# A change to a kernel

A Trainium2 kernel in raw Bass. Each change is traced through the code before it is run; then its result is given, and at the end why.

## The inputs

From the reference program:

~~~python
D_MODEL = 2048
BATCH = 1
SEQ = 256
DEPTH = 2
N_A_LAYERS = DEPTH // 2
N_B_LAYERS = DEPTH - N_A_LAYERS
Q_BLOCK = 128
ROPE_THETA = 10000.0
NORM_EPS = 1e-6
MLA_HEADS = 12
MLA_NOPE_DIM = 128
MLA_ROPE_DIM = 64
MLA_V_DIM = 128
Q_LORA_RANK = 512
KV_LORA_RANK = 512
DIFF_HEADS = 6
DIFF_HEAD_DIM = 128
DIFF_V_DIM = 2 * DIFF_HEAD_DIM
MEM_TOKENS = 256
MEM_HEADS = 4
MEM_HEAD_DIM = 128
D_FF = 5632
CONV_WIDTH = 3
A_IN_WIDTH = Q_LORA_RANK + KV_LORA_RANK + MLA_ROPE_DIM + MEM_HEADS * MEM_HEAD_DIM
B_IN_WIDTH = DIFF_HEADS * 2 * DIFF_HEAD_DIM + MEM_HEADS * MEM_HEAD_DIM
A_OUT_WIDTH = MLA_HEADS * MLA_V_DIM + MEM_HEADS * MEM_HEAD_DIM
B_OUT_WIDTH = DIFF_HEADS * DIFF_V_DIM + MEM_HEADS * MEM_HEAD_DIM
SHARED_KV_WIDTH = DIFF_HEADS * (2 * DIFF_HEAD_DIM + DIFF_V_DIM)
kernel_name = 'hybrid_mla_diffattn_yoco_convffn'
~~~

The reference program's inputs, by name, type and shape:

~~~text
x: float32 [1, 256, 2048]
mem: float32 [1, 256, 2048]
positions: int32 [1, 256]
a_attn_norm_pre: float32 [1, 2048]
a_w_in: float32 [1, 2048, 1600]
a_q_norm: float32 [1, 512]
a_w_uq: float32 [1, 512, 2304]
a_kv_norm: float32 [1, 512]
a_w_ukv: float32 [1, 512, 3072]
a_mem_norm: float32 [1, 2048]
a_w_mem_kv: float32 [1, 2048, 1024]
a_w_o: float32 [1, 2048, 2048]
a_attn_norm_post: float32 [1, 2048]
shared_kv_norm: float32 [2048]
shared_w_kv: float32 [2048, 3072]
b_attn_norm_pre: float32 [1, 2048]
b_w_in: float32 [1, 2048, 2048]
b_lambda_q1: float32 [1, 128]
b_lambda_k1: float32 [1, 128]
b_lambda_q2: float32 [1, 128]
b_lambda_k2: float32 [1, 128]
b_subln: float32 [1, 256]
b_mem_norm: float32 [1, 2048]
b_w_mem_kv: float32 [1, 2048, 1024]
b_w_o: float32 [1, 2048, 2048]
b_attn_norm_post: float32 [1, 2048]
ffn_norm_pre: float32 [2, 2048]
ffn_w_in: float32 [2, 2048, 11264]
ffn_conv_w: float32 [2, 3, 11264]
ffn_conv_b: float32 [2, 11264]
ffn_w_out: float32 [2, 5632, 2048]
ffn_norm_post: float32 [2, 2048]
~~~

## The kernel

This version passes the check below. Parts that the changes do not touch are left out, as marked.

~~~python
import math
from contextlib import ExitStack
import numpy as np
import concourse.bass as bass
from concourse import mybir
P = 128
F32 = mybir.dt.float32
F32R = mybir.dt.float32r
BF16 = mybir.dt.bfloat16
I32 = mybir.dt.int32
ALU = mybir.AluOpType
ACT = mybir.ActivationFunctionType
AX = mybir.AxisListType.X
S = 256
M = 256
TT = S // P
D = 2048
KC = D // P
AH, NOPE, RD = 12, 128, 64
LORA = 512
BH, HD, VD = 6, 128, 256
MH = 4
F = 5632
FC = F // P
EPS = 1e-6
LAMBDA_INIT = 0.8 - 0.6 * math.exp(-0.3)
THETA = 10000.0
SCALE_A = float(NOPE + RD) ** -0.5
# ... lines 29 to 34 stand in the diff
LSTEPS = LORA // P // 2
FSTEPS = FC // 2
FJ = F // 512
MEMA, MEMA_T = 0, 0
MEMB, MEMB_T = MEMA + 2 * DSTEPS, MEMA_T + 2
QLAT, QLAT_T = MEMB + 2 * DSTEPS, MEMB_T + 2
KVLAT, KVLAT_T = QLAT + DSTEPS, QLAT_T + 1
KVW = LORA + RD
QMEM, QMEM_T = KVLAT + KC, KVLAT_T + 1
UQ, UQ_T = QMEM + DSTEPS, QMEM_T + 1
UKV, UKV_T = UQ + 6 * LSTEPS, UQ_T + 6
OA, OA_T = UKV + 6 * LSTEPS, UKV_T + 6
IN0, IN0_T = OA + 4 * DSTEPS, OA_T + 4
OUT0, OUT0_T = IN0 + 2 * FJ * DSTEPS, IN0_T + 2 * FJ
SKV, SKV_T = OUT0 + 4 * FSTEPS, OUT0_T + 4
BQ, BQ_T = SKV + BH * DSTEPS, SKV_T + BH
OB, OB_T = BQ + 4 * DSTEPS, BQ_T + 4
IN1, IN1_T = OB + 4 * DSTEPS, OB_T + 4
OUT1, OUT1_T = IN1 + 2 * FJ * DSTEPS, IN1_T + 2 * FJ
STEPS, TILES = OUT1 + 4 * FSTEPS, OUT1_T + 4
# ... lines 55 to 58 left out
GAIN_ROWS = {}
# ... lines 60 to 62 left out
    GAIN_ROWS[_name] = _row
# ... lines 64 to 71 left out
SUB_BANKS = (4, 5, 2 - 2 * (OB_T % 2), 3 - 2 * (OB_T % 2), 6, 7)
def groups_before(phase, kind=None):
    return sum(n for k, n in GROUPS[:phase] if kind in (None, k))
def val(const, per, i):
    return const if i is None else i * per + const
def program(nc, x_in, mem_in, positions, inv_freq, w, vec, out):
    with ExitStack() as ctx:
        sem = lambda name: ctx.enter_context(nc.semaphore(name))
# ... lines 80 to 82 left out
        KB = 1024
        X0, XT0, RING0, KVB0, H0, M0 = 0, 16 * KB, 48 * KB, 96 * KB, 104 * KB, 192 * KB
        x = at("x", [P, TT, D], F32, X0)
        xT_hi = at("xT_hi", [P, KC, S], F32R, XT0)
        xT_lo = at("xT_lo", [P, KC, S], F32R, XT0 + 16 * KB)
# ... lines 88 to 90 left out
        y_f = at("y_f", [P, TT, D], F32, XT0)
        gain_f = at("gain_f", [P, D], F32, XT0 + 16 * KB)
# ... lines 93 to 96 left out
        mTb_hi = at("mTb_hi", [P, KC, M], F32R, H0 + 32 * KB)
        mTb_lo = at("mTb_lo", [P, KC, M], F32R, H0 + 48 * KB)
# ... lines 99 to 104 left out
        turns = at("turns", [P, 2, TT, 96], F32, KVB0 + KB)
# ... lines 106 to 129 left out
        y_o = at("y_o", [P, TT, D], F32, H0 + 24 * KB)
# ... lines 131 to 138 left out
        diag = at("diag", [P, TT, P], F32, m + 1024)
# ... lines 140 to 144 left out
        ssp = at("ssp", [P, 2, 8], F32, m + 4224)
        nrm = at("nrm", [P, 8], F32, m + 4288)
        osum = at("osum", [P, 3, 12], F32, m + 4320)
        neglam = at("neglam", [P, 4], F32, m + 4480)
        eps = at("eps", [P, 1], F32, m + 4512)
# ... lines 150 to 152 left out
        ps = ctx.enter_context(nc.psum_tensor("ps", [P, 8, 512], F32))
        w_landed = [sem(f"w_landed{k}") for k in range(R)]
# ... lines 155 to 157 left out
        x_landed = [sem(f"x_landed{t}") for t in range(TT)]
        gain_landed = sem("gain_landed")
        out_stored = sem("out_stored")
# ... lines 161 to 166 stand in the diff
        pool_step = sem("pool_step")
        tr_ready = sem("tr_ready")
        tr_copied = sem("tr_copied")
        tr_hi = sem("tr_hi")
        tr_lo = sem("tr_lo")
        sq_ready = sem("sq_ready")
        sq_dve = sem("sq_dve")
        ss_ready = sem("ss_ready")
        std_ready = sem("std_ready")
        diag_ready = sem("diag_ready")
        x_piece = sem("x_piece")
# ... lines 178 to 263 left out
        def _(pool):
# ... lines 265 to 275 left out
            nc.gpsimd.memset(eps[:, :], EPS).then_inc(consts_ready, 1)
# ... lines 277 to 279 left out
            pool.dma_start(gain_o[:, :], vec["a_post"].partition_broadcast(P))\
                .then_inc(gain_landed, 16)
            for k, (name, dst, step) in enumerate((("ffn_post0", gain_f, OUT0),
                                                   ("b_post", gain_o, OUT0),
                                                   ("ffn_post1", gain_f, OUT1))):
                if dst is gain_f:
                    pool.wait_ge(step_used, step)
                else:
                    pool.wait_ge(step_used, SKV)
                pool.dma_start(dst[:, :], vec[name].partition_broadcast(P)).then_inc(gain_landed, 16)
        @blk.tensor
        def _(pe):
            def release(tile_no, per=0, i=None):
                if tile_no >= 2:
# ... lines 294 to 304 stand in the diff
                    slot = (s0 + k) % R
                    for c in range(chunks):
                        wh = w_hi[:, slot, c * width:(c + 1) * width]
                        wl = w_lo[:, slot, c * width:(c + 1) * width]
# ... lines 309 to 315 stand in the diff
                            last = n_ch == steps * chunks - 1
                            a_hi, a_lo = xhi[:, ch, tok], xlo[:, ch, tok]
                            pairs = [(a_hi, cols(wh)), (a_hi, cols(wl)), (a_lo, cols(wh))]
                            if mode == "T":
                                pairs = [(b, a) for a, b in (pairs[0], pairs[2], pairs[1])]
# ... lines 321 to 327 stand in the diff
            every = slice(0, S)
            tok_t = [slice(0, P), slice(P, S)]
            def n_parts(width=512):
                return [("N", t, 0, width, tok_t[t], whole(width)) for t in range(TT)]
# ... lines 332 to 334 left out
            def kv_parts():
                ks = [("T", 0, 256 * h, 256, every,
                       (lambda a, h=h: a[:, 256 * h:256 * h + P])) for h in range(2)]
                pick = lambda a: a.rearrange("p (h n) -> p h n", h=2)[:, :, P:2 * P]
                return ks + [("N", 1, 256 * t, 256, tok_t[t], pick) for t in range(TT)]
# ... lines 340 to 344 left out
            done = {"C": 0, "N": 0}
            items_done = [0]
            def phase_free():
                if done["N"]:
                    pe.wait_ge(tr_lo, done["N"])
                if done["C"]:
# ... lines 351 to 364 stand in the diff
                for g in range(chunks // 2):
                    if g >= 4:
                        pe.wait_ge(tr_lo, done["N"] + g - 3)
                    norm_group(src, g, diag)
# ... lines 369 to 377 stand in the diff
                done["N"] += DSTEPS
            def rope_transpose(bank, blocks, rope_no):
                pe.wait_ge(rope_ready, rope_no)
                for k, src in enumerate(blocks):
                    mm = nc.tensor.transpose(ps[:, bank, P * k:P * (k + 1)], src, ident[:, :])
                mm.then_inc(tr_ready, 1)
                done["C"] += 1
            rot = scratch[:, 0].rearrange("p a b -> p (a b)")
            def attend(items, km, vm, first_item):
                phase_free()
                pe.wait_ge(pair_act, pair_count[0])
                pe.wait_ge(pair_dve, pair_count[0])
                t0 = first_item
                def scores(t):
                    kind, h = items[t]
                    lag = 2 if is_b else 4
                    if t >= lag:
                        pe.wait_ge(e_ready, t0 + t - lag + 1)
                    if kind == "mem":
                        b = 2 * (t % 2) if is_b else t % 4
                        for q in range(TT):
                            mm = nc.tensor.matmul(ps[:, b, 256 * q:256 * q + M],
                                                  qm[:, h, q * P:(q + 1) * P], km[:, h, :],
                                                  start=q == 0, stop=True, skip_group_check=True)
                    else:
                        for j in range(2 if kind == "diff" else 1):
                            b = 2 * (t % 2) + j if is_b else t % 4
                            for q in range(TT):
                                dst = ps[:, b, P * q:P * q + (q + 1) * P]
# ... lines 407 to 438 left out
                def outputs(t):
# ... lines 440 to 454 left out
                    else:
# ... lines 456 to 459 left out
                        mm = nc.tensor.matmul(dst[:, VD:2 * VD], p[:, 2 * P:3 * P], v_b[:, 1, h, :],
# ... lines 461 to 465 left out
                lead = 2 if is_b else 3
# ... lines 467 to 479 left out
            nc.tensor.transpose(ps[:, 4, 0:N_GAIN], gain_rows[0:N_GAIN, :],
                                ident[0:N_GAIN, 0:N_GAIN]).then_inc(tr_ready, 1)
            for layer in range(2):
                for k in range(4):
                    mm = nc.tensor.transpose(ps[:, 5 + layer, 88 * k:88 * (k + 1)],
                                             conv_rows[:, layer, k, :], ident[0:2 * FC, 0:2 * FC])
                mm.then_inc(tr_ready, 1)
# ... lines 487 to 497 stand in the diff
            norm_transpose(lat[:, 0], 4, 3)
            product(QMEM, DSTEPS, QMEM_T, xT_hi, xT_lo, t_parts())
            norm_transpose(lat[:, 1], 4, 4, diag_kv)
            rope_transpose(6, [rot[:, P * t:P * (t + 1)] for t in range(TT)], 1)
            qpe_blocks = [rot[:, P * t:P * (t + 1)] for t in range(TT)]
            for j in range(6):
# ... lines 504 to 506 left out
                else:
                    if j >= 3:
                        pe.wait_ge(tr_copied, groups_before(T_QPE, "C") + j - 2)
                    rope_transpose(4 + (j - 1) % 2, qpe_blocks, 1 + j)
            for j in range(6):
                product(UKV + j * LSTEPS, LSTEPS, UKV_T + j, latk_hi, latk_lo, kv_parts())
                if j == 0:
                    pe.wait_ge(tr_copied, groups_before(T_QPE, "C") + 4)
                    rope_transpose(5, qpe_blocks, 7)
            pe.wait_ge(tr_lo, done["N"])
            pair_count[0] = OA_T
            attend(ITEMS_A, kmT_a, vm_a, 0)
            def wide_product(s0, t0, steps, xhi, xlo, late=(), first_chunk=0):
                with pe.Fori(0, 2) as i:
# ... lines 521 to 527 stand in the diff
                norm_product(x, diag_no, s_in, DSTEPS, t_in, xT_hi, xT_lo, t_parts())
                with pe.Fori(0, FJ - 1) as i:
                    for j in (1, 2):
                        tiles(j, per=2 * DSTEPS, i=i, per_t=2)
                tiles(2 * FJ - 1)
                h_count[0] += FJ
                pe.wait_ge(h_lo, h_count[0] - 1)
                wide_product(s_out, t_out, FSTEPS, hT_hi, hT_lo, [(FSTEPS - 2, h_lo, h_count[0])])
            h_count = [0]
            pe.wait_ge(o_lo, items_done[0] - 2)
            wide_product(OA, OA_T, DSTEPS, xT_hi, xT_lo, [(DSTEPS - 1, o_lo, items_done[0])])
            ffn(IN0, IN0_T, OUT0, OUT0_T, 5)
            kb_blocks = [rot[:, 512 * t + P * g:512 * t + P * (g + 1)]
                         for g in range(2) for t in range(TT)]
# ... lines 542 to 548 stand in the diff
                    pe.wait_ge(tr_copied, c0 + j - 2)
                rope_transpose(4 + (j - 1) % 2, kb_blocks, 7 + j)
# ... lines 551 to 568 left out
            base_n = done["N"]
            for h in range(BH):
# ... lines 571 to 573 left out
                for c in range(2):
                    for t in range(TT):
                        o0 = 256 * c + P * t
                        mm = nc.tensor.transpose(ps[:, SUB_BANKS[h], o0:o0 + P],
                                                 o_nat[:, h, t, P * c:P * (c + 1)], ident[:, :])
                mm.then_inc(tr_ready, 1)
# ... lines 580 to 586 stand in the diff
            act.dma_start(conv_rows[:, :, :, :].rearrange("c l j p -> c (l j p)"), vec["conv"])\
                .then_inc(small_landed, 16)
# ... lines 589 to 591 left out
            for t in range(TT):
                act.dma_start(pos_i[:, t:t + 1],
# ... lines 594 to 600 stand in the diff
                    width = KVW
                if i is None and UQ <= s < UKV:
                    width = 2 * 384
                act.wait_ge(w_landed[s % R], val(16 * (s // R + 1), 16 * per // R, i))
                if s >= R:
                    act.wait_ge(step_used, val(s - R + 1, per, i))
                nc.scalar.activation(w_hi[:, s % R, 0:width], w_raw[:, s % R, 0:width], ACT.Copy)\
                    .then_inc(hi_ready, 1)
            def splits_to(s):
# ... lines 610 to 620 stand in the diff
                for k, (src, col) in enumerate(pieces):
                    a = nc.scalar.activation(unused(2 * k, src.free_size()), src, ACT.Square,
# ... lines 623 to 629 stand in the diff
                    for g0, hi in targets:
                        for c in range(2):
                            ch = 2 * g + c
# ... lines 633 to 639 stand in the diff
                act.wait_ge(tr_ready, count["tr"])
                nc.scalar.activation(dst, ps[:, bank, 0:dst.free_size()], ACT.Copy)\
                    .then_inc(tr_copied, 1)
            act.wait_ge(consts_ready, 4)
            act.wait_ge(mem_landed[0], 16)
            squares([(mem[:, 0, :], ssp[:, 0, 0:1])])
# ... lines 646 to 652 stand in the diff
                act.wait_ge(step_used, s_end)
                nc.scalar.activation(kT[:, heads, :].rearrange("p h s -> p (h s)"),
                                     ps[:, 2 * (t % 2), :], ACT.Copy).then_inc(pair_act, 1)
            splits_to(MEMA + DSTEPS + AHEAD)
# ... lines 657 to 660 left out
            act.wait_ge(lam_prod, 1)
            nc.scalar.activation(neglam[:, 2:4], neglam[:, 0:2], ACT.Exp).then_inc(lam_exp, 1)
# ... lines 663 to 674 stand in the diff
                act.wait_ge(step_used, s_end)
                pr = 2 * (t % 2)
                nc.scalar.activation(lat[:, k, 0, :], ps[:, pr, :], ACT.Copy).then_inc(pair_act, 1)
# ... lines 678 to 684 stand in the diff
                act.wait_ge(step_used, s_end)
                pr = 2 * (t % 2)
                nc.scalar.activation(rawv[:, :, 0:width], ps[:, pr:pr + 2, 0:width], ACT.Copy)\
                    .then_inc(pair_act, 1)
# ... lines 689 to 698 left out
            act.wait_ge(step_used, UQ)
            nc.scalar.activation(qmT_a[:, 0:2, :].rearrange("p h s -> p (h s)"),
                                 ps[:, 2 * (QMEM_T % 2), :], ACT.Copy).then_inc(pair_act, 1)
            split_transposes(4, [(GAIN_ROWS["kv_norm"], latk_hi)])
            copy_transposed(kpT[:, :], 6)
            for j in range(6):
# ... lines 705 to 707 left out
                act.wait_ge(step_used, UQ + (j + 1) * LSTEPS)
                pr = 2 * ((UQ_T + j) % 2)
# ... lines 710 to 717 left out
            def attend(items, first_item, scale):
# ... lines 719 to 743 left out
                def output(t):
                    kind, h = items[t]
                    act.wait_ge(o_ready, t0 + t + 1)
                    src = ps[:, 6 + t % 2, :]
                    if kind == "diff":
                        for q in range(TT):
                            a = nc.scalar.activation(
                                unused(2 * (t % 2) + q, VD), src[:, VD * q:VD * (q + 1)], ACT.Square,
                                accum_out=osum[:, 0, 2 * h + q:2 * h + q + 1])
                        a.then_inc(o_hi, 1)
                    else:
                        ch = h if kind == "mla" else 12 + h
                        nc.scalar.activation(xT_hi[:, ch, :], src[:, 0:S], ACT.Copy).then_inc(o_hi, 1)
                for t in range(len(items) + 2):
# ... lines 758 to 763 left out
                    if is_b and t == len(items) - 1:
                        act.wait_ge(o_hi, t0 + BH)
                        nc.scalar.activation(osum[:, 1, :], osum[:, 0, :], ACT.Sqrt, bias=eps[:, :],
# ... lines 767 to 809 stand in the diff
                    act.wait_ge(step_used, val(s_in + (j + 1) * DSTEPS, 2 * DSTEPS, i))
                    for m4 in range(4):
                        ch = i * 4 + (m4 + j * FC)
                        a = nc.scalar.activation(
# ... lines 814 to 816 left out
                            bias=conv[:, layer, 3, bass.ds(ch, 1)])
                    a.then_inc(pair_act, 1)
                def gate(i):
                    act.wait_ge(pair_dve, val(t_in + 1, 2, i))
                    nc.scalar.activation(scratch[:, 0], scratch[:, 0],
                                         ACT.Gelu_apprx_tanh).then_inc(gate_ready, 1)
                def hi_half(i):
                    act.wait_ge(h_ready, val(g_count + 1, 1, i))
                    nc.scalar.activation(hT_hi[:, bass.ds(i * 4, 4), :], scratch[:, 1],
                                         ACT.Copy).then_inc(h_hi, 1)
                with act.Fori(0, FJ) as i:
                    for j in range(2):
                        for k in range(DSTEPS):
# ... lines 830 to 834 left out
                                gate(i)
                            if ahead == 6 and j == 1:
# ... lines 837 to 848 stand in the diff
                if j:
                    copy_transposed(kT_b[:, 2 * j - 2:2 * j, :].rearrange("p h s -> p (h s)"),
                                    4 + (j - 1) % 2)
                raw_epilogue(SKV_T + j, 256, SKV + (j + 1) * DSTEPS)
# ... lines 853 to 862 left out
            act.wait_ge(step_used, OB)
            nc.scalar.activation(qmT_b[:, 0:2, :].rearrange("p h s -> p (h s)"),
                                 ps[:, 2 * ((BQ_T + 3) % 2), :], ACT.Copy).then_inc(pair_act, 1)
# ... lines 866 to 868 left out
            for h in range(BH):
                count["tr"] += 1
                act.wait_ge(tr_ready, count["tr"])
                for c in range(2):
                    g0 = GAIN_ROWS["subln"] + c
                    a = nc.scalar.activation(xT_hi[:, 2 * h + c, :],
# ... lines 875 to 885 stand in the diff
            def link(ins, base=0):
                linked[0] += 1
# ... lines 888 to 894 stand in the diff
                    width = KVW
                if i is None and UQ <= s < UKV:
                    width = 2 * 384
                dve.wait_ge(hi_ready, val(s + 1, per, i))
                nc.vector.tensor_tensor(w_lo[:, s % R, 0:width], w_raw[:, s % R, 0:width],
                                        w_hi[:, s % R, 0:width].bitcast(F32), ALU.subtract)\
                    .then_inc(lo_ready, 1)
            def splits_to(s):
# ... lines 903 to 916 stand in the diff
            def norm(parts, dst=diag):
                count["sq"] += 1
                dve.wait_ge(sq_ready, count["sq"])
# ... lines 920 to 926 stand in the diff
                    for g0, hi, lo in targets:
                        for c in range(2):
                            ch = 2 * g + c
                            d = nc.vector.scalar_tensor_tensor(
                                out=lo[:, ch, :], in0=ps[:, 4 + g % 4, 256 * c:256 * c + S],
# ... lines 932 to 938 stand in the diff
                link(nc.vector.tensor_copy(pos_f[:, :], pos_i[:, :]))
                for t in range(TT):
                    d = nc.vector.tensor_scalar(angle[:, t, :], freq[:, :], pos_f[:, t:t + 1], None,
                                                ALU.mult)
# ... lines 943 to 966 left out
            nc.vector.tensor_tensor_reduce(
                out=squared, in0=mem[:, 1, :], in1=mem[:, 1, :], scale=1.0, scalar=0.0,
                op0=ALU.mult, op1=ALU.add, accum_out=ssp[:, 1, 0:1]).then_inc(sq_dve, 1)
# ... lines 970 to 978 left out
            def v_epilogue(t, v, heads, s_end):
                dve.wait_ge(step_used, s_end)
                nc.vector.tensor_copy(v[:, :, heads, :].rearrange("p t h n -> p t (h n)"),
                                      ps[:, 2 * (t % 2) + 1, :].rearrange("p (t n) -> p t n", t=2))\
                    .then_inc(pair_dve, 1)
            splits_to(MEMA + DSTEPS + AHEAD)
            angles_and_lambda()
            v_epilogue(MEMA_T, vm_a, slice(0, 2), MEMA + DSTEPS)
            dve.wait_ge(lam_exp, 1)
            link(nc.vector.tensor_tensor(neglam[:, 0:1], neglam[:, 3:4], neglam[:, 2:3], ALU.subtract))
            link(nc.vector.tensor_scalar_add(neglam[:, 0:1], neglam[:, 0:1], -LAMBDA_INIT))
# ... lines 990 to 998 stand in the diff
            tmp = scratch[:, 1].rearrange("p a b -> p (a b)")
            def rotate(semaphore, value, row, width, c0, half, twice=False):
                dve.wait_ge(semaphore, value)
                v4 = lambda a: a[:, 0:TT * row].rearrange("p (t n) -> p t n", t=TT)[:, :, 0:width]\
                    .rearrange("p t (g d) -> p t g d", d=2 * half)
                xr, tr = v4(raw), v4(tmp)
# ... lines 1005 to 1010 left out
                if not twice:
                    d.then_inc(pair_dve, 1)
# ... lines 1013 to 1043 left out
            def attend(items, first_item, scale):
# ... lines 1045 to 1086 left out
                def output(t):
                    kind, h = items[t]
                    dve.wait_ge(o_hi, t0 + t + 1)
                    src = ps[:, 6 + t % 2, :]
# ... lines 1091 to 1098 left out
                for t in range(len(items) + 3):
# ... lines 1100 to 1105 left out
                    if is_b and t >= len(items):
                        if t == len(items):
                            dve.wait_ge(ostd_ready, 1)
                            link(nc.vector.reciprocal(osum[:, 2, :], osum[:, 1, :]))
                        for h in range(2 * (t - len(items)), 2 * (t - len(items)) + 2):
                            rstd = osum[:, 2, 2 * h:2 * h + 2].unsqueeze(2)
                            nc.vector.tensor_tensor(o_nat[:, h], o_nat[:, h],
# ... lines 1113 to 1155 stand in the diff
                def other_taps(i, j):
                    dve.wait_ge(pair_act, val(t_in + j + 1, 2, i))
                    for shift in (1, 2):
# ... lines 1159 to 1168 left out
                    d.then_inc(pair_dve, 1)
                def gate_times_value(i):
                    dve.wait_ge(pair_dve, val(t_in + 2, 2, i))
                    dve.wait_ge(gate_ready, val(g_count + 1, 1, i))
                    nc.vector.tensor_tensor(scratch[:, 1], scratch[:, 0], scratch[:, 1], ALU.mult)\
                        .then_inc(h_ready, 1)
                def lo_half(i):
                    dve.wait_ge(h_hi, val(g_count + 1, 1, i))
# ... lines 1177 to 1188 left out
                            if ahead == 7 and j == 1:
                                lo_half(i)
                assert linked[0] - before == 2
# ... lines 1192 to 1204 stand in the diff
                splits_to(SKV + (j + 1) * DSTEPS + AHEAD)
                dve.wait_ge(pair_act, SKV_T + j + 1)
                pr = 2 * ((SKV_T + j) % 2)
# ... lines 1208 to 1213 left out
            dve.wait_ge(step_used, OB)
            nc.vector.tensor_copy(qmT_b[:, 2:4, :].rearrange("p h s -> p (h s)"),
                                  ps[:, 2 * ((BQ_T + 3) % 2) + 1, :]).then_inc(pair_dve, 1)
            attend(ITEMS_B, len(ITEMS_A), SCALE_B)
            for h in range(BH):
                count["N"] += 1
                dve.wait_ge(tr_hi, count["N"])
                for c in range(2):
                    g0 = GAIN_ROWS["subln"] + c
                    d = nc.vector.scalar_tensor_tensor(
                        out=xT_lo[:, 2 * h + c, :], in0=ps[:, SUB_BANKS[h], 256 * c:256 * c + S],
                        scalar=gcol[:, g0:g0 + 1], in1=xT_hi[:, 2 * h + c, :].bitcast(F32),
# ... lines 1226 to 1237 stand in the diff
        "b_lambda_k2", "b_subln", "b_mem_norm", "b_w_mem_kv", "b_w_o", "b_attn_norm_post",
        "ffn_norm_pre", "ffn_w_in", "ffn_conv_w", "ffn_conv_b", "ffn_w_out", "ffn_norm_post"]
# ... lines 1240 to 1283 left out
~~~

## The check

Each version is built for the chip and then run in the instruction-level simulator with its race detector on. The run must end, and the outputs must be finite and agree with the reference within bounds. A version can fail by a data race, a semaphore race, a deadlock, NaN or inf, wrong values, a read of memory that it has not written, or a refusal by the build. The simulator fills memory that was never written with NaN and refuses most reads of bytes that still belong to an earlier tile.

## Change 1, to the kernel above

~~~diff
--- before.py
+++ after.py
@@ -29,6 +29,7 @@
 SCALE_B = float(HD) ** -0.5
 NEG = -3.0e38
 R = 4
+HOLD = R
 AHEAD = 3
 CUT = 7
 DSTEPS = KC // 2
@@ -161,6 +162,8 @@
         hi_ready = sem("hi_ready")
         lo_ready = sem("lo_ready")
         step_used = sem("step_used")
+        first_bank_done = sem("first_bank_done")
+        bank_squared = sem("bank_squared")
         pair_act = sem("pair_act")
         pair_dve = sem("pair_dve")
         consts_ready = sem("consts_ready")
@@ -294,11 +297,15 @@
                     pe.wait_ge(pair_act, val(tile_no - 1, per, i))
                     pe.wait_ge(pair_dve, val(tile_no - 1, per, i))
             def product(s0, steps, tile_no, xhi, xlo, parts, width=512, chunks=2, per=0, i=None,
-                        per_t=0, first_chunk=0, late=(), after=None):
+                        per_t=0, first_chunk=0, late=(), after=None, hold=0):
                 release(tile_no, per_t, i)
                 pair = 2 * (tile_no % 2)
-                for k in range(steps):
-                    pe.wait_ge(lo_ready, val(s0 + k + 1, per, i))
+                held = range(steps - hold, steps)
+                turns = [(k, parts) for k in range(steps - hold)]
+                turns += [(k, [part]) for part in parts for k in held] if hold else []
+                for k, parts_now in turns:
+                    if k not in held or parts_now[0] is parts[0]:
+                        pe.wait_ge(lo_ready, val(s0 + k + 1, per, i))
                     for step, semaphore, value in late:
                         if k == step:
                             pe.wait_ge(semaphore, value)
@@ -309,7 +316,7 @@
                         n_ch = k * chunks + c
                         ch = (first_chunk + n_ch) % (steps * chunks)
                         seen = set()
-                        for mode, bank, o0, on, tok, cols in parts:
+                        for mode, bank, o0, on, tok, cols in parts_now:
                             dst = ps[:, bank if bank >= 4 else pair + bank, o0:o0 + on]
                             first = n_ch == 0 and bank not in seen
                             seen.add(bank)
@@ -321,7 +328,10 @@
                             for q, (st, mv) in enumerate(pairs):
                                 mm = nc.tensor.matmul(dst, st, mv, start=first and q == 0,
                                                       stop=last and q == 2, skip_group_check=True)
-                    mm.then_inc(step_used, 1)
+                    if k not in held or parts_now[0] is parts[-1]:
+                        mm.then_inc(step_used, 1)
+                    elif k == steps - 1:
+                        mm.then_inc(first_bank_done, 1)
                     if after:
                         after(k)
             whole = lambda n: (lambda a: a[:, 0:n])
@@ -351,14 +361,15 @@
                     pe.wait_ge(tr_copied, done["C"])
                 if items_done[0]:
                     pe.wait_ge(o_lo, items_done[0])
-            def norm_group(src, g, diag=diag):
+            def norm_group(src, g, diag=diag, tiles=range(TT)):
                 for c in range(2):
-                    for t in range(TT):
+                    for t in tiles:
                         f0 = (2 * g + c) * P
                         mm = nc.tensor.matmul(ps[:, 4 + g % 4, 256 * c + P * t:256 * c + P * t + P],
                                               src[:, t, f0:f0 + P], diag[:, t, :],
-                                              start=True, stop=True)
-                mm.then_inc(tr_ready, 1)
+                                              start=True, stop=True, skip_group_check=True)
+                if TT - 1 in tiles:
+                    mm.then_inc(tr_ready, 1)
             def norm_transpose(src, chunks, diag_no, diag=diag):
                 phase_free()
                 pe.wait_ge(diag_ready, diag_no)
@@ -369,9 +380,15 @@
                 done["N"] += chunks // 2
             def norm_product(src, diag_no, *args):
                 phase_free()
-                pe.wait_ge(diag_ready, diag_no)
-                for g in range(4):
-                    norm_group(src, g)
+                if src is x:
+                    for t in range(TT):
+                        pe.wait_ge(diag_ready, diag_no + t)
+                        for g in range(4):
+                            norm_group(src, g, tiles=[t])
+                else:
+                    pe.wait_ge(diag_ready, diag_no)
+                    for g in range(4):
+                        norm_group(src, g)
                 base_n = done["N"]
                 late = [(k, tr_lo, base_n + k + 1) for k in range(DSTEPS)]
                 product(*args, late=late, after=lambda k: k < 4 and norm_group(src, 4 + k))
@@ -487,11 +504,18 @@
             done["C"] = 3
             norm_product(mem, 1, MEMA, DSTEPS, MEMA_T, mTa_hi, mTa_lo, kv_parts())
             product(MEMA + DSTEPS, DSTEPS, MEMA_T + 1, mTa_hi, mTa_lo, kv_parts())
-            norm_transpose(x, KC, 2)
-            for j in range(2):
-                product(MEMB + j * DSTEPS, DSTEPS, MEMB_T + j, mTb_hi, mTb_lo, kv_parts())
-            pe.wait_ge(tr_lo, done["N"])
-            product(QLAT, DSTEPS, QLAT_T, xT_hi, xT_lo, n_parts())
+            product(MEMB, DSTEPS, MEMB_T, mTb_hi, mTb_lo, kv_parts())
+            phase_free()
+            pe.wait_ge(diag_ready, 2)
+            base_n = done["N"]
+            def x_group(g):
+                if g >= 4:
+                    pe.wait_ge(tr_lo, base_n + g - 3)
+                norm_group(x, g)
+            product(MEMB + DSTEPS, DSTEPS, MEMB_T + 1, mTb_hi, mTb_lo, kv_parts(), after=x_group)
+            done["N"] += DSTEPS
+            product(QLAT, DSTEPS, QLAT_T, xT_hi, xT_lo, n_parts(),
+                    late=[(k, tr_lo, base_n + k + 1) for k in range(DSTEPS)])
             kpe_parts = [("N", 7, RD * t, RD, tok_t[t], (lambda a: a[:, LORA:KVW]))
                          for t in range(TT)]
             product(KVLAT, KC, KVLAT_T, xT_hi, xT_lo, n_parts() + kpe_parts, width=KVW, chunks=1)
@@ -521,7 +545,7 @@
                     for j in range(2):
                         product(s0 + j * steps, steps, t0 + j, xhi, xlo, n_parts(),
                                 per=2 * steps, i=i, per_t=2, late=late if j == 0 else (),
-                                first_chunk=first_chunk)
+                                first_chunk=first_chunk, hold=HOLD if j == 1 else 0)
             def ffn(s_in, t_in, s_out, t_out, diag_no):
                 tiles = lambda j, **kw: product(s_in + j * DSTEPS, DSTEPS, t_in + j, xT_hi, xT_lo,
                                                 t_parts(), **kw)
@@ -542,7 +566,7 @@
             skv_tile = lambda j, **kw: product(SKV + j * DSTEPS, DSTEPS, SKV_T + j, xT_hi, xT_lo,
                                                n_parts(), **kw)
             c0 = groups_before(T_KB, "C")
-            norm_product(x, 6, SKV, DSTEPS, SKV_T, xT_hi, xT_lo, n_parts())
+            norm_product(x, 7, SKV, DSTEPS, SKV_T, xT_hi, xT_lo, n_parts())
             for j in range(1, BH):
                 skv_tile(j)
                 if j >= 3:
@@ -580,7 +604,7 @@
             done["N"] += BH
             wide_product(OB, OB_T, DSTEPS, xT_hi, xT_lo,
                          [(MH // 2 + h, tr_lo, base_n + h + 1) for h in range(BH)], MEM_CHUNK)
-            ffn(IN1, IN1_T, OUT1, OUT1_T, 7)
+            ffn(IN1, IN1_T, OUT1, OUT1_T, 9)
         @blk.scalar
         def _(act):
             act.dma_start(gain_rows[0:N_GAIN, :], vec["gains"]).then_inc(small_landed, 16)
@@ -594,7 +618,7 @@
                               positions[t * P:(t + 1) * P].rearrange("(p a) -> p a", a=1))\
                     .then_inc(rope_landed, 16)
             n_split = [0]
-            count = {"C": 0, "N": 0, "tr": 0, "sq": 0, "std": 0}
+            count = {"C": 0, "N": 0, "tr": 0, "sq": 0, "std": 0, "held": 0}
             def split(s, per=0, i=None):
                 width = 1024
                 if i is None and KVLAT <= s < QMEM:
@@ -610,11 +634,11 @@
                 for k in range(n_split[0], min(s, STEPS)):
                     split(k)
                 n_split[0] = max(n_split[0], min(s, STEPS))
-            def root(n, width):
+            def root(width, t0=0, t1=TT):
                 count["std"] += 1
                 act.wait_ge(ss_ready, count["std"])
-                nc.scalar.activation(nrm[:, 2:4], nrm[:, 0:2], ACT.Sqrt, bias=eps[:, :],
-                                     scale=1.0 / width).then_inc(std_ready, 1)
+                nc.scalar.activation(nrm[:, 2 + t0:2 + t1], nrm[:, t0:t1], ACT.Sqrt,
+                                     bias=eps[:, :], scale=1.0 / width).then_inc(std_ready, 1)
             squared = scratch[:, :, :, :].rearrange("p a b c -> p (a b c)").bitcast(BF16)
             unused = lambda k, n: squared[:, 1024 * k:1024 * k + n]
             def squares(pieces):
@@ -623,7 +647,7 @@
                                              accum_out=col)
                 a.then_inc(sq_ready, 1)
                 count["sq"] += 1
-            def split_transposes(chunks, targets, following=None):
+            def split_transposes(chunks, targets, following=None, start=3):
                 for g in range(chunks // 2):
                     count["tr"] += 1
                     act.wait_ge(tr_ready, count["tr"])
@@ -633,7 +657,7 @@
                             a = nc.scalar.activation(hi[:, ch, :], ps[:, 4 + g % 4, 256 * c:256 * c + S],
                                                      ACT.Copy, scale=gcol[:, g0 + ch:g0 + ch + 1])
                     a.then_inc(tr_hi, 1)
-                    if following is not None and g >= 3:
+                    if following is not None and g >= start:
                         splits_to(following + min(g + 1, CUT))
             def copy_transposed(dst, bank):
                 count["tr"] += 1
@@ -646,7 +670,7 @@
             copy_transposed(gcol[:, 0:N_GAIN], 4)
             for layer in range(2):
                 copy_transposed(conv[:, layer].rearrange("p j c -> p (j c)"), 5 + layer)
-            root(1, D)
+            root(D)
             splits_to(MEMA + AHEAD)
             split_transposes(KC, [(GAIN_ROWS["a_mem"], mTa_hi), (GAIN_ROWS["b_mem"], mTb_hi)], MEMA)
             def kv_epilogue(t, kT, heads, s_end):
@@ -663,12 +687,12 @@
             for t in range(TT):
                 act.wait_ge(x_landed[t], 16)
             squares([(x[:, t, :], ssp[:, t, 0:1]) for t in range(TT)])
-            root(1, D)
+            root(D)
             splits_to(MEMB + AHEAD)
             kv_epilogue(MEMA_T + 1, kmT_a, slice(2, 4), MEMB)
-            split_transposes(KC, [(GAIN_ROWS["a_pre"], xT_hi)])
             splits_to(MEMB + DSTEPS + AHEAD)
             kv_epilogue(MEMB_T, kmT_b, slice(0, 2), MEMB + DSTEPS)
+            split_transposes(KC, [(GAIN_ROWS["a_pre"], xT_hi)], MEMB + DSTEPS + AHEAD, 0)
             splits_to(QLAT + AHEAD)
             kv_epilogue(MEMB_T + 1, kmT_b, slice(2, 4), QLAT)
             def latent_epilogue(k, t, s_end):
@@ -678,7 +702,7 @@
                 act.wait_ge(pair_act, t + 1)
                 act.wait_ge(pair_dve, t + 1)
                 squares([(lat[:, k, u, :], ssp[:, u, 0:1]) for u in range(TT)])
-                root(1, LORA)
+                root(LORA)
             def to_scratch(dst, src):
                 return nc.scalar.activation(dst, src, ACT.Copy).then_inc(raw_ready, 1)
             def raw_epilogue(t, width, s_end):
@@ -767,43 +791,46 @@
                                              scale=1.0 / VD).then_inc(ostd_ready, 1)
             sums = stat[:, :, 4:8]
             attend(ITEMS_A, 0, SCALE_A)
-            def wide_epilogue(s0, t0, steps):
-                splits_to(s0 + AHEAD)
-                lead, end = n_split[0] - s0, min(s0 + 4 * steps + AHEAD, STEPS)
-                def turn(i, static=False):
-                    for j in range(2):
-                        for k in range(steps):
-                            if not static or s0 + (2 * i + j) * steps + k + lead < end:
-                                split(s0 + j * steps + k + lead, 2 * steps, i)
-                            if k + lead + 1 - steps != AHEAD:
-                                continue
-                            act.wait_ge(step_used, val(s0 + (j + 1) * steps, 2 * steps, i))
-                            for u in range(TT):
-                                a = nc.scalar.activation(
-                                    unused(2 * j + u, 512), ps[:, 2 * ((t0 + j) % 2) + u, :],
-                                    ACT.Square, accum_out=ssp[:, u, bass.ds(i * 2 + j, 1)])
-                            a.then_inc(pair_act, 1)
-                if lead == AHEAD and end < STEPS:
-                    with act.Fori(0, 2) as i:
-                        turn(i)
-                else:
-                    for i in range(2):
-                        turn(i, static=True)
-                n_split[0] = end
             pieces = [0]
-            def residual_norm(last=False):
-                root(4, D)
-                if last:
-                    return
-                cols = []
-                for q in range(4):
-                    pieces[0] += 1
-                    act.wait_ge(x_piece, pieces[0])
-                    t, half = q // 2, q % 2
-                    a = nc.scalar.activation(unused(q, 1024), x[:, t, half * 1024:(half + 1) * 1024], ACT.Square,
-                                             accum_out=ssp[:, t, half:half + 1])
-                a.then_inc(sq_ready, 1)
-                root(2, D)
+            def wide_epilogue(s0, t0, steps, last=False):
+                end = s0 + 4 * steps
+                for j in range(3):
+                    splits_to(s0 + (j + 1) * steps + AHEAD)
+                    act.wait_ge(step_used, s0 + (j + 1) * steps)
+                    for u in range(TT):
+                        a = nc.scalar.activation(
+                            unused(2 * (j % 2) + u, 512), ps[:, 2 * ((t0 + j) % 2) + u, :],
+                            ACT.Square, accum_out=ssp[:, u, j:j + 1])
+                    a.then_inc(pair_act, 1)
+                splits_to(end)
+                def last_tile(t):
+                    return nc.scalar.activation(unused(t, 512), ps[:, 2 * ((t0 + 3) % 2) + t, :],
+                                                ACT.Square, accum_out=ssp[:, t, 3:4])
+                def updated(t):
+                    for half in range(2):
+                        pieces[0] += 1
+                        act.wait_ge(x_piece, pieces[0])
+                        a = nc.scalar.activation(unused(2 + half, 1024),
+                                                 x[:, t, half * 1024:(half + 1) * 1024],
+                                                 ACT.Square, accum_out=ssp[:, t, half:half + 1])
+                    a.then_inc(sq_ready, 1)
+                count["held"] += 2
+                act.wait_ge(first_bank_done, count["held"])
+                last_tile(0).then_inc(bank_squared, 1)
+                root(D, 0, 1)
+                if not last:
+                    splits_to(end + 1)
+                    updated(0)
+                act.wait_ge(step_used, end)
+                last_tile(1).then_inc(pair_act, 1)
+                if not last:
+                    root(D, 0, 1)
+                root(D, 1, 2)
+                if not last:
+                    splits_to(end + 2)
+                    updated(1)
+                    root(D, 1, 2)
+                    splits_to(end + AHEAD)
             def ffn_epilogues(layer, s_in, t_in, g_count):
                 splits_to(s_in + CUT)
                 def first_tap(i, j):
@@ -837,12 +864,9 @@
                                 hi_half(i)
                 n_split[0] = s_in + 2 * FJ * DSTEPS + CUT
             wide_epilogue(OA, OA_T, DSTEPS)
-            residual_norm()
-            splits_to(IN0 + AHEAD)
             split_transposes(KC, [(GAIN_ROWS["ffn_pre"], xT_hi)], IN0)
             ffn_epilogues(0, IN0, IN0_T, 0)
             wide_epilogue(OUT0, OUT0_T, FSTEPS)
-            residual_norm()
             split_transposes(KC, [(GAIN_ROWS["shared"], xT_hi), (GAIN_ROWS["b_pre"], xbT_hi)], SKV)
             for j in range(BH):
                 splits_to(SKV + (j + 1) * DSTEPS + AHEAD)
@@ -875,11 +899,9 @@
                                              ps[:, SUB_BANKS[h], 256 * c:256 * c + S], ACT.Copy, scale=gcol[:, g0:g0 + 1])
                 a.then_inc(tr_hi, 1)
             wide_epilogue(OB, OB_T, DSTEPS)
-            residual_norm()
             split_transposes(KC, [(GAIN_ROWS["ffn_pre"] + KC, xT_hi)], IN1)
             ffn_epilogues(1, IN1, IN1_T, FJ)
-            wide_epilogue(OUT1, OUT1_T, FSTEPS)
-            residual_norm(last=True)
+            wide_epilogue(OUT1, OUT1_T, FSTEPS, last=True)
         @blk.vector
         def _(dve):
             linked = [0]
@@ -888,7 +910,7 @@
                 ins.then_inc(dve_link, 1)
                 dve.wait_ge(dve_link, base + linked[0])
             n_split = [0]
-            count = {"N": 0, "sq": 0, "std": 0, "gain": 0, "rope": 0}
+            count = {"N": 0, "sq": 0, "std": 0, "gain": 0, "bank": 0}
             def split(s, per=0, i=None):
                 width = 1024
                 if i is None and KVLAT <= s < QMEM:
@@ -903,14 +925,15 @@
                 for k in range(n_split[0], min(s, STEPS)):
                     split(k)
                 n_split[0] = max(n_split[0], min(s, STEPS))
-            def sums(parts):
-                nc.vector.reduce_sum(nrm[:, 0:2], ssp[:, :, 0:parts], axis=AX).then_inc(ss_ready, 1)
-            def inverse_std():
+            def sums(parts, t0=0, t1=TT):
+                nc.vector.reduce_sum(nrm[:, t0:t1], ssp[:, t0:t1, 0:parts], axis=AX)\
+                    .then_inc(ss_ready, 1)
+            def inverse_std(t0=0, t1=TT):
                 count["std"] += 1
                 dve.wait_ge(std_ready, count["std"])
-                link(nc.vector.reciprocal(nrm[:, 4:6], nrm[:, 2:4]))
-            def diagonal(dst):
-                for t in range(TT):
+                link(nc.vector.reciprocal(nrm[:, 4 + t0:4 + t1], nrm[:, 2 + t0:2 + t1]))
+            def diagonal(dst, tiles=range(TT)):
+                for t in tiles:
                     d = nc.vector.tensor_scalar(dst[:, t, :], ident[:, :], nrm[:, 4 + t:5 + t], None,
                                                 ALU.mult)
                 d.then_inc(diag_ready, 1)
@@ -920,7 +943,7 @@
                 sums(parts)
                 inverse_std()
                 diagonal(dst)
-            def split_transposes(chunks, targets, following=None):
+            def split_transposes(chunks, targets, following=None, start=3):
                 for g in range(chunks // 2):
                     count["N"] += 1
                     dve.wait_ge(tr_hi, count["N"])
@@ -932,7 +955,7 @@
                                 scalar=gcol[:, g0 + ch:g0 + ch + 1], in1=hi[:, ch, :].bitcast(F32),
                                 op0=ALU.mult, op1=ALU.subtract)
                     d.then_inc(tr_lo, 1)
-                    if following is not None and g >= 3:
+                    if following is not None and g >= start:
                         splits_to(following + min(g + 1, CUT))
             def angles_and_lambda():
                 dve.wait_ge(rope_landed, 16 * N_ROPE)
@@ -990,9 +1013,9 @@
             norm(1)
             splits_to(MEMB + AHEAD)
             v_epilogue(MEMA_T + 1, vm_a, slice(2, 4), MEMB)
-            split_transposes(KC, [(GAIN_ROWS["a_pre"], xT_hi, xT_lo)])
             splits_to(MEMB + DSTEPS + AHEAD)
             v_epilogue(MEMB_T, vm_b, slice(0, 2), MEMB + DSTEPS)
+            split_transposes(KC, [(GAIN_ROWS["a_pre"], xT_hi, xT_lo)], MEMB + DSTEPS + AHEAD, 0)
             splits_to(QLAT + AHEAD)
             v_epilogue(MEMB_T + 1, vm_b, slice(2, 4), QLAT)
             raw = scratch[:, 0].rearrange("p a b -> p (a b)")
@@ -1113,43 +1136,58 @@
                                                     rstd.to_broadcast([P, TT, VD]), ALU.mult)\
                                 .then_inc(on_scaled, 1)
             attend(ITEMS_A, 0, SCALE_A)
-            def wide_epilogue(s0, t0, steps, y, gain):
-                splits_to(s0 + AHEAD)
-                lead, end = n_split[0] - s0, min(s0 + 4 * steps + AHEAD, STEPS)
+            def wide_epilogue(s0, t0, steps, y, gain, last=False):
                 count["gain"] += 1
-                def turn(i, static=False):
-                    for j in range(2):
-                        for k in range(steps):
-                            if not static or s0 + (2 * i + j) * steps + k + lead < end:
-                                split(s0 + j * steps + k + lead, 2 * steps, i)
-                            if k + lead + 1 - steps != AHEAD:
-                                continue
-                            if j == 0:
-                                dve.wait_ge(gain_landed, 16 * count["gain"])
-                            dve.wait_ge(pair_act, val(t0 + j + 1, 2, i))
-                            pr = 2 * ((t0 + j) % 2)
-                            cols = bass.ds(i * 1024 + 512 * j, 512)
-                            nc.vector.tensor_tensor(
-                                y[:, :, cols], ps[:, pr:pr + 2, :],
-                                gain[:, cols].unsqueeze(1).to_broadcast([P, TT, 512]), ALU.mult)\
-                                .then_inc(pair_dve, 1)
-                if lead == AHEAD and end < STEPS:
-                    with dve.Fori(0, 2) as i:
-                        turn(i)
-                else:
-                    for i in range(2):
-                        turn(i, static=True)
-                n_split[0] = end
-            def residual(y, t_end):
-                dve.wait_ge(pair_dve, t_end)
-                sums(4)
-                inverse_std()
-                for q in range(4):
-                    t, half = q // 2, q % 2
-                    cols = slice(half * 1024, (half + 1) * 1024)
-                    nc.vector.scalar_tensor_tensor(
-                        out=x[:, t, cols], in0=y[:, t, cols], scalar=nrm[:, 4 + t:5 + t],
-                        in1=x[:, t, cols], op0=ALU.mult, op1=ALU.add).then_inc(x_piece, 1)
+                end = s0 + 4 * steps
+                for j in range(3):
+                    splits_to(s0 + (j + 1) * steps + AHEAD)
+                    if j == 0:
+                        dve.wait_ge(gain_landed, 16 * count["gain"])
+                    dve.wait_ge(pair_act, t0 + j + 1)
+                    pr, cols = 2 * ((t0 + j) % 2), slice(512 * j, 512 * (j + 1))
+                    nc.vector.tensor_tensor(
+                        y[:, :, cols], ps[:, pr:pr + 2, :],
+                        gain[:, cols].unsqueeze(1).to_broadcast([P, TT, 512]), ALU.mult)\
+                        .then_inc(pair_dve, 1)
+                splits_to(end)
+                def last_tile(t):
+                    return nc.vector.tensor_tensor(y[:, t, 1536:2048],
+                                                   ps[:, 2 * ((t0 + 3) % 2) + t, :],
+                                                   gain[:, 1536:2048], ALU.mult)
+                def update(t):
+                    inverse_std(t, t + 1)
+                    for half in range(2):
+                        cols = slice(half * 1024, (half + 1) * 1024)
+                        nc.vector.scalar_tensor_tensor(
+                            out=x[:, t, cols], in0=y[:, t, cols], scalar=nrm[:, 4 + t:5 + t],
+                            in1=x[:, t, cols], op0=ALU.mult, op1=ALU.add).then_inc(x_piece, 1)
+                def sum_updated(t):
+                    count["sq"] += 1
+                    dve.wait_ge(sq_ready, count["sq"])
+                    sums(2, t, t + 1)
+                def next_diagonal(t):
+                    inverse_std(t, t + 1)
+                    diagonal(diag, [t])
+                count["bank"] += 1
+                dve.wait_ge(bank_squared, count["bank"])
+                link(last_tile(0))
+                sums(4, 0, 1)
+                update(0)
+                if not last:
+                    splits_to(end + 1)
+                    sum_updated(0)
+                dve.wait_ge(pair_act, t0 + 4)
+                last_tile(1).then_inc(pair_dve, 1)
+                sums(4, 1, 2)
+                if not last:
+                    next_diagonal(0)
+                dve.wait_ge(pair_dve, t0 + 4)
+                update(1)
+                if not last:
+                    splits_to(end + 2)
+                    sum_updated(1)
+                    next_diagonal(1)
+                    splits_to(end + AHEAD)
             def ffn_epilogues(layer, s_in, t_in, g_count):
                 splits_to(s_in + CUT)
                 before = linked[0]
@@ -1192,13 +1230,9 @@
                 linked[0] = before + 2 * FJ
                 n_split[0] = s_in + 2 * FJ * DSTEPS + CUT
             wide_epilogue(OA, OA_T, DSTEPS, y_o, gain_o)
-            residual(y_o, OA_T + 4)
-            norm(2)
             split_transposes(KC, [(GAIN_ROWS["ffn_pre"], xT_hi, xT_lo)], IN0)
             ffn_epilogues(0, IN0, IN0_T, 0)
             wide_epilogue(OUT0, OUT0_T, FSTEPS, y_f, gain_f)
-            residual(y_f, OUT0_T + 4)
-            norm(2)
             split_transposes(KC, [(GAIN_ROWS["shared"], xT_hi, xT_lo),
                                   (GAIN_ROWS["b_pre"], xbT_hi, xbT_lo)], SKV)
             for j in range(BH):
@@ -1226,12 +1260,9 @@
                         op0=ALU.mult, op1=ALU.subtract)
                 d.then_inc(tr_lo, 1)
             wide_epilogue(OB, OB_T, DSTEPS, y_o, gain_o)
-            residual(y_o, OB_T + 4)
-            norm(2)
             split_transposes(KC, [(GAIN_ROWS["ffn_pre"] + KC, xT_hi, xT_lo)], IN1)
             ffn_epilogues(1, IN1, IN1_T, FJ)
-            wide_epilogue(OUT1, OUT1_T, FSTEPS, y_f, gain_f)
-            residual(y_f, OUT1_T + 4)
+            wide_epilogue(OUT1, OUT1_T, FSTEPS, y_f, gain_f, last=True)
 _INS = ["x", "mem", "positions", "a_attn_norm_pre", "a_w_in", "a_q_norm", "a_w_uq", "a_kv_norm",
         "a_w_ukv", "a_mem_norm", "a_w_mem_kv", "a_w_o", "a_attn_norm_post", "shared_kv_norm",
         "shared_w_kv", "b_attn_norm_pre", "b_w_in", "b_lambda_q1", "b_lambda_k1", "b_lambda_q2",
~~~

### Trace

1. Hunks in order.
 - `HOLD = R` (4). Semaphores `first_bank_done` and `bank_squared`.
 - `product` gains `hold`: the last steps run once per part, and `step_used` rises only on the last part.
 - `norm_group` takes `tiles`. `norm_product` on `x` waits `diag_no + t`.
 - The transposes of `x` move into the second MEMB product, and QLAT gets `late`.
 - `wide_product` holds when `j == 1`. Diagonal numbers 6 and 7 become 7 and 9.
 - ACT: `root` works on column ranges, `split_transposes` gets `start`, `wide_epilogue` is unrolled with `residual_norm` folded in.
 - DVE: the matching changes to `sums`, `inverse_std`, `diagonal` and `wide_epilogue`.

2. `product` with hold 4, steps 8. The turns are k=0..3 with both parts, then part 0 for k=4..7, then part 1 for k=4..7. `first` needs n_ch==0, which lies in k=0, so each bank is started once. `last` falls on k=7 for each bank. The second pass has no `lo_ready` wait; the same PE waited for those steps in the first. The local name `turns` hides the SBUF tensor only inside `product`.

3. Can four held slots starve the ring? ACT's split of step s waits `step_used >= s - R + 1`. The last held step, s0+7, needs s0+4, which the four unheld steps give. Slots s0+4..s0+7 are four distinct residues, and s0+8 needs s0+5, the held step 4 of part 1. Nothing is overwritten before its second read. With steps 22 the held steps are 18..21, and the same sums hold. No cycle.

4. `first_bank_done`: the `pe.Fori(0, 2)` body increments once per trip, at tiles t0+1 and t0+3. ACT adds 2 per wide product and waits 2, 4, 6, 8. One engine increments in order, so the count is met only by t0+3.

5. PSUM for the last tile. ACT `last_tile(0)` reads the pair's bank 0 while PE writes its bank 1. DVE reads bank 0 after `bank_squared`. ACT reads bank 1 after `step_used` end, and DVE reads it after `pair_act` t0+4. The skill's PSUM page makes a collision a matter of one bank and quadrant; here no bank has two engines at once. Release of tile t0+5 waits `pair_act` and `pair_dve` at t0+4; the DVE increment follows `last_tile(0)` on the same queue.

6. Count match across ACT and DVE, with n before. DVE `ss_ready`: `sums(4,0,1)` n+1, `sums(2,0,1)` n+2, `sums(4,1,2)` n+3, `sums(2,1,2)` n+4. ACT roots: columns 0, 0, 1, 1, the same order. DVE `inverse_std`: `update(0)`, `next_diagonal(0)`, `update(1)`, `next_diagonal(1)`, that is columns 0, 0, 1, 1. With `last` both sides do column 0 then 1. It matches.

7. Does this interleaving deadlock? ACT: root n+1, split(end), `updated(0)` on `x_piece`, `step_used` end, `last_tile(1)`, two roots. DVE: `update(0)`, split(end), `sum_updated(0)`, `pair_act` t0+4, `last_tile(1)`, sums, `next_diagonal(0)`. split(end) needs `step_used` end-3, which PE reaches without either engine, since `splits_to(end)` came first. split(end+1) needs end-2, already past. Each wait points to something earlier.

8. Is `y` read too early? `update(0)` reads y[:,0,0:2048], and no `pair_dve` wait precedes it now. `link(last_tile(0))` waits for a later DVE instruction than the j=0..2 multiplies. The skill's PSUM page calls the VectorE queue strict FIFO, and its DVE page has the next op start only after the pipe empties, with a semaphore for visibility; the link supplies that semaphore. The kernel also leans on one increment at the end of a run, as in `diagonal`. `update(1)` waits `pair_dve` t0+4. This closes.

9. Junk squares: tile j=2 writes `unused(0)` and `unused(1)`, and `last_tile` writes the same two slots. Is anything between them? DVE waits `pair_act` t0+3 before its multiply, then splits s0+3*steps+3..end-1; PE waits their `lo_ready` before `first_bank_done`, which ACT awaits. Ordered by semaphores. `updated` uses slots 2 and 3: j=1's use lies further back, and t=0 to t=1 goes through `sq_ready`, `ss_ready` and root n+2.

10. `nrm` and `ssp`. nrm[:,4] is rewritten in `next_diagonal(0)` after the x updates read it: `x_piece`, ACT, `sq_ready` and DVE order that. nrm[:,2] is rewritten by ACT after `ss_ready` n+2, behind the linked reciprocal. `updated(0)` writes ssp[:,0,0:2] after `x_piece`, hence after `sums(4,0,1)`; ssp[:,1,0:4] stays whole until `sums(4,1,2)`.

11. Split transposes by t. `diag_ready` runs 1 mem, 2 x, 3 and 4 latents, 5 and 6 OA, 7 and 8 OUT0, 9 and 10 OB. PE asks 5, 7, 9 plus t. The t=0 groups read x[:,0] and diag[:,0], final by then, while DVE updates x[:,1]. The groups write columns 0 and 256 of banks 4..7, later 128 and 384. `start=True` clears bits, not data, by the PSUM page, and nothing accumulates. `tr_ready` rises only with t=1, so ACT never reads the bank half done. `phase_free` precedes them.

12. MEMB with `after=x_group`. Initial `lo_ready` is MEMB+11, enough for k=0..2. Group g needs k=g done; its follow-up splits up to MEMB+12+g.
 - g=0: split MEMB+11 needs `step_used` MEMB+8, met.
 - k=4 needs MEMB+13, given by g=1; `x_group(4)` then waits `tr_lo` base+1, from g=0.
 - k=7 needs MEMB+16, from g=4; `x_group(7)` waits base+4.
 - g=6: split MEMB+17 needs MEMB+14, that is k=5 done.
 
 QLAT release (tile 4) wants `pair_act` 3, and `kv_epilogue(MEMB_T)` came before the transposes. QLAT k=7 waits base+8, so bank 7 is drained before KVLAT writes it. `done["N"]` becomes 16 for the latent phase. Banks 4..7 are not in the kv parts.

13. Reuse of memory. y_f lies over xT_hi; ACT rewrites xT_hi only after `tr_ready`, hence after diagonal t=1 and `update(1)`. gain_f lies over xT_lo, rewritten by DVE after its own finished reads. The sync queue and the placement of mTa are left out; the writes to xT now come later than before, behind the first MEMB product.

14. Operands: `last_tile` on DVE has one PSUM input and one SBUF input of equal shape; `reduce_sum` goes to one fp32 column; ACT writes bf16 junk to SBUF. All legal.

15. Weighing: no fault stands. The riskiest new access is the `update(0)` read of `y` without the old `pair_dve` wait, closed by `link(last_tile(0))`. Forecast: the version passes, with a residual doubt over hidden lines such as other callers of `root`.

Verdict before the run: it passes the check (chance of passing: 85 in 100).

### Result

The version passed the check.

## Why change 1 passed

A near version deadlocked:

~~~text
DeadlockException: Deadlock detected!
simulate(): machine quiescent with 41 timeline(s) still parked — deadlock:
  core 0 I-10146: parked on SemWait { wait: SyncWait { sync_type: semaphore, id: 118, ant_name: Some("pair_dve"), wait_mode: sem_ge_reg, wait_value: None, wait_reg: Some("Activation_tmp_10143") }, receive_overhead_ns: 8 }
  core 0 I-13838: parked on SemWait { wait: SyncWait { sync_type: semaphore, id: 113, ant_name: Some("lo_ready"), wait_mode: sem_ge_reg, wait_value: None, wait_reg: Some("SP_tmp_558") }, receive_overhead_ns: 0 }
[cut]
~~~

From that version to this one:

~~~diff
--- before.py
+++ after.py
@@ -805,7 +805,6 @@
                 splits_to(end)
                 def last_tile(t):
-                    a = nc.scalar.activation(unused(t, 512), ps[:, 2 * ((t0 + 3) % 2) + t, :],
-                                             ACT.Square, accum_out=ssp[:, t, 3:4])
-                    a.then_inc(bank_squared, 1)
+                    return nc.scalar.activation(unused(t, 512), ps[:, 2 * ((t0 + 3) % 2) + t, :],
+                                                ACT.Square, accum_out=ssp[:, t, 3:4])
                 def updated(t):
                     for half in range(2):
@@ -818,5 +817,5 @@
                 count["held"] += 2
                 act.wait_ge(first_bank_done, count["held"])
-                last_tile(0)
+                last_tile(0).then_inc(bank_squared, 1)
                 root(D, 0, 1)
                 if not last:
@@ -824,5 +823,5 @@
                     updated(0)
                 act.wait_ge(step_used, end)
-                last_tile(1)
+                last_tile(1).then_inc(pair_act, 1)
                 if not last:
                     root(D, 0, 1)
@@ -1153,6 +1152,4 @@
                 splits_to(end)
                 def last_tile(t):
-                    count["bank"] += 1
-                    dve.wait_ge(bank_squared, count["bank"])
                     return nc.vector.tensor_tensor(y[:, t, 1536:2048],
                                                    ps[:, 2 * ((t0 + 3) % 2) + t, :],
@@ -1172,4 +1169,6 @@
                     inverse_std(t, t + 1)
                     diagonal(diag, [t])
+                count["bank"] += 1
+                dve.wait_ge(bank_squared, count["bank"])
                 link(last_tile(0))
                 sums(4, 0, 1)
@@ -1178,4 +1177,5 @@
                     splits_to(end + 1)
                     sum_updated(0)
+                dve.wait_ge(pair_act, t0 + 4)
                 last_tile(1).then_inc(pair_dve, 1)
                 sums(4, 1, 2)
~~~

The change takes the last tile out of the loop whose one `a.then_inc(pair_act, 1)` served every tile, so it could most easily break by leaving `pair_act` one short. `last_tile(1).then_inc(pair_act, 1)` keeps the count: three increments for j=0..2 and this one make four, matching the tiles that `release` and the FFN epilogues count.

The near version gave both ACT halves `bank_squared` and `pair_act` nothing. With `OA_T` = 19 and `IN0_T` = 23, `pair_act` ended the OA epilogue at 22, while DVE's `pair_dve` reached 23. ACT's first `first_tap` brings `pair_act` to 23, but DVE's `other_taps` waits for `val(t_in + j + 1, 2, i)`, which is 24. DVE stops, so `pair_dve` cannot reach the 24 that ACT's `gate` wants. The message shows a register wait on `pair_dve` with `Activation_tmp_10143`, likely that gate, and an SP wait on `lo_ready`, which the stopped DVE no longer raises. The order of `gate` against the second `first_tap` is left out, so the exact pair is likely, not proved.

The rule comes from the code: each tile must raise `pair_act` and `pair_dve` once, since the waits are tile numbers.

The trace in hindsight. The forecast was right. Step 5 decided it: it follows `pair_act` t0+4 from ACT's last half to DVE and to the release of tile t0+5. It does not add up all four increments or follow them into the FFN loop, where the near version stopped.

Step 8 is overstated: "the next op start only after the pipe empties" omits the DVE page's "A next op that is not held starts earlier". The link and the FIFO order are what remain of its argument. The recounts in steps 3, 4, 6, 11 and 12 hold.

Step 13 leaves open the sync queue and the placement of mTa, and step 15 hidden callers of `root`; the simulator pass settles those for the checker. Ordering on a chip was not run.

To carry over. When a tile is taken out of a loop and split into halves with semaphores of their own, add up the per-tile semaphore's increments again and compare them with the tile numbers that the next phase's waits expect.
